# Two transformer layers with convolution, pooling and three attention kinds

A Trainium2 kernel in raw Bass, and a series of changes to it. Each change is traced through the code, then its result is given.

Each phase is a projection whose weights are streamed in chunks of four 128-row tiles. The sync queue loads a chunk into one of four `raw` slots, the scalar engine copies it to `w_hi` in `split_hi`, the vector engine writes the remainder to `w_lo` in `split_lo`, and the tensor engine accumulates three products per tile in `proj`. The two splits run three chunks ahead of the matmuls, ordered by `raw_loaded`, `hi_ready`, `lo_ready` and `chunk_used`. Attention runs beside the projections: each engine's `heads_step` issues a step for a given part (`v`, `q`, `k`, `w`, `x`) and chunk, and `last_heads_step` finishes the last two groups beside the first `out2` pair. Counting semaphores such as `attended`, `att_sq_ready`, `att_stat_done`, `att_root_ready` and `heads_done` order these steps across engines.

## The inputs

The reference program's inputs, by name, type and shape:

~~~text
x: float32 [1, 256, 2048]
mem: float32 [1, 256, 2048]
g_mix: float32 [1, 2048]
g_mem: float32 [1, 2048]
w_in: float32 [1, 2048, 3584]
conv_w: float32 [1, 3, 768]
pool_w: float32 [1, 4, 192, 192]
pool_scale: float32 [1, 768]
w_kv: float32 [1, 2048, 1024]
w_out: float32 [1, 2048, 2048]
g_ffn: float32 [1, 2048]
w_up: float32 [1, 2048, 11264]
ffn_conv_w: float32 [1, 3, 11264]
ffn_conv_b: float32 [1, 11264]
w_down: float32 [1, 5632, 2048]
g_final: float32 [2048]
norm_attn_2: float32 [1, 2048]
w_in_2: float32 [1, 2048, 6144]
lambda_qk_2: float32 [1, 4, 64]
subln_2: float32 [1, 128]
w_out_2: float32 [1, 2048, 2048]
norm_ffn_2: float32 [1, 2048]
w_gate_2: float32 [1, 2048, 5632]
w_up_2: float32 [1, 2048, 5632]
w_down_2: float32 [1, 5632, 2048]
norm_final_2: float32 [2048]
~~~

## The kernel

This version passes the check below. Parts that the changes do not touch are left out, as marked.

~~~python
import math
from contextlib import ExitStack
import numpy as np
import concourse.bass as bass
from concourse import mybir
F32, F32R = mybir.dt.float32, mybir.dt.float32r
ACT, ALU, AX = mybir.ActivationFunctionType, mybir.AluOpType, mybir.AxisListType
P = 128
S = 256
D = 2048
KT = D // P
FF = 5632
FT = FF // P
N_HEADS_X = 4
N_HEADS_A = 8
N_HEADS_B = 8
RING = 4
CHUNK_K = 4
PAIR = 2 * P
LOOKAHEAD = 3
WINDOWS = (2, 4, 8, 16)
GROUP = 192
PAD = max(WINDOWS)
ROT_A, ROT_B = 32, 16
LAM_INIT = 0.8 - 0.6 * math.exp(-0.3 * 0)
EPS, SUBLN_EPS = 1e-6, 1e-5
Z_CB, Z_CC, Z_CX, Z_PV, Z_Q, Z_K, Z_V = 0, 6, 12, 18, 24, 28, 32
Z_INVCNT, Z_POOLW = 36, 40
POOL_BLOCKS = [(h, a, b) for h in range(2) for b in range(3) for a in range(3) if abs(a - b) < 2]
POOL_PARTS = [[(0, 128, 0)], [(0, 64, 0), (64, 128, 1)], [(0, 128, 1)],
              [(0, 128, 2)], [(0, 64, 2), (64, 128, 3)], [(0, 128, 3)]]
class Phase:
    def __init__(self, name, k_tiles, pairs, kind):
        self.name, self.k_tiles, self.pairs, self.kind = name, k_tiles, pairs, kind
        self.chunks = k_tiles // CHUNK_K
        self.order = (0, 2, 3, 1) if name in ("out1", "out2") else tuple(range(self.chunks))
def phases():
    out = [Phase("kv", KT, 4, "z"), Phase("in1", KT, 14, "z"), Phase("out1", KT, 8, "res"),
           Phase("up1", KT, 44, "ffn"), Phase("down1", FT, 8, "res2"), Phase("in2", KT, 24, "z"),
           Phase("out2", KT, 8, "res"), Phase("up2", KT, 44, "glu"), Phase("down2", FT, 8, "last")]
    chunk = pair = 0
    res, glu = KT, 0
    slot = [0] * RING
    for n, ph in enumerate(out):
        ph.index = n
        ph.chunk0, ph.pair0, ph.slot0 = chunk, pair, list(slot)
        ph.res0, ph.glu0 = res, glu
        ph.slot_uses = [len(range(s, ph.chunks, RING)) for s in range(RING)]
        chunk += ph.pairs * ph.chunks
        pair += ph.pairs
        slot = [a + ph.pairs * b for a, b in zip(slot, ph.slot_uses)]
        res += ph.pairs if ph.kind in ("res", "res2", "last") else 0
        glu += ph.pairs // 2 if ph.kind in ("ffn", "glu") else 0
    return out
IN1_ORDER = [Z_Q // 2, Z_Q // 2 + 1] + [Z_PV // 2 + t for t in range(3)] + \
            [base // 2 + t for t in range(3) for base in (Z_CC, Z_CX, Z_CB)]
HEADS_AT = {2: [(0, "v")], 3: [(0, "q")], 4: [(0, "k")], 5: [(0, "w"), (1, "v")], 6: [(1, "q")], 7: [(1, "k")], 8: [(1, "w")]}
POOL_AT = {4: 0, 5: 1, 6: 2, 7: 3, 9: 4, 10: 5}
CONV_AT = {8: 0, 11: 1, 13: 2}
POOL_MM_AT = 12
class Heads:
    def __init__(self, t, kind, zq, zk, zv, mix, sub=None):
        self.t, self.kind, self.zq, self.zk, self.zv, self.mix, self.sub = t, kind, zq, zk, zv, mix, sub
        self.comps = 2 if kind == "B" else 1
    def number(self, h):
        return 2 * self.t + h
def heads_x(t):
    return Heads(t, "X", Z_Q + 2 * t, Z_K + 2 * t, Z_V + 2 * t, 12 + 2 * t)
def heads_b(g):
    return Heads(2 + 2 * g, "B", 0, 2, 4, 8 + 2 * g, 2 * g)
def heads_a(g):
    return Heads(3 + 2 * g, "A", 6, 8, 10, 2 * g)
def heads_beside(at):
    if at is None or at == "tail":
        return []
    if isinstance(at, int):
        return [(heads_x(t), part) for t, part in HEADS_AT.get(at, [])]
    m, g = at
    first = isinstance(g, int) and g == 0
    out = []
    if m < 3 and not first:
# ... lines 82 to 88 left out
    def __init__(self):
        self.base, self.local, self.start = 0, 0, 0
    def step(self):
        self.local += 1
        return self.base + self.local
    def now(self):
        return self.base + self.local
    def enter(self, i, first, per):
        self.start = self.base + self.local
        self.base, self.local = self.start + (i - first) * per, 0
    def leave(self, first, end, per):
        assert self.local == per, (self.local, per)
        self.base, self.local = self.start + (end - first) * per, 0
def build(nc, xT, memT, w_kv, w_in, w_out, w_up, w_down, w_in_2, w_out_2, w_up_2, w_gate_2, w_down_2,
          gains, conv_w, pool_w, pool_scale, ffn_conv_w, ffn_conv_b, lambda_qk, subln,
          ident_c, logc_c, ropea_c, ropeb_c, invcnt_c, outT):
    PH = phases()
    by_name = {ph.name: ph for ph in PH}
    ctx = ExitStack()
    with ctx:
        def sem(name):
            return ctx.enter_context(nc.semaphore(name))
        def sb(name, shape, dt=F32):
            return ctx.enter_context(nc.sbuf_tensor(name, shape, dt))
# ... lines 113 to 148 left out
        with ExitStack() as mixer:
            z = mixer.enter_context(nc.sbuf_tensor("z", [P, 48, S], F32))
            mixs = mixer.enter_context(nc.sbuf_tensor("mixs", [P, KT, 2, S], F32R))
            sc = mixer.enter_context(nc.sbuf_tensor("sc", [P, 2, 2, 2, S], F32))
        acts = sb("acts", [P, FT, 2, S], F32R)
        proj = ctx.enter_context(nc.psum_tensor("proj", [P, 4, 512], F32))
        misc = ctx.enter_context(nc.psum_tensor("misc", [P, 4, 512], F32))
# ... lines 156 to 178 left out
        probs_turned, probs_copied, attended, att_sq_ready, att_stat_done, att_root_ready, att_y_ready, att_hi_ready = sem("probs_turned"), sem("probs_copied"), sem("attended"), sem("att_sq_ready"), sem("att_stat_done"), sem("att_root_ready"), sem("att_y_ready"), sem("att_hi_ready")
        moving = {"kv": mixs, "in1": xs, "out1": mixs, "up1": xs, "down1": acts, "in2": xs, "out2": mixs, "up2": xs, "down2": acts}
        gain_row = {"x": 0, "mem": 1, "out1": 2, "out2": 5, "down1": 7}
        N_BLOCK, N_FINAL = 3, 6
        inputs = {"kv": (mixs_ready, 0, 2), "in1": (xs_ready, 0, 2), "up1": (xs_ready, 8, 2), "down1": (acts_ready, 0, 2),
                  "in2": (xs_ready, 16, 2), "up2": (xs_ready, 24, 2), "down2": (acts_ready, FT // 2, 2)}
        def weight_columns(ph, i, a, at):
# ... lines 186 to 192 left out
            if ph.name == "up2":
                return (w_gate_2, w_up_2)[a], PAIR * i
            w = {"kv": w_kv, "in1": w_in, "out1": w_out, "down1": w_down, "in2": w_in_2, "out2": w_out_2, "down2": w_down_2}[ph.name]
            return w, PAIR * (2 * i + a)
        POOLW_LOADS = 16 * (1 + sum(max(a * P, g * GROUP) < min((a + 1) * P, (g + 1) * GROUP) and
                                    max(b * P, g * GROUP) < min((b + 1) * P, (g + 1) * GROUP)
                                    for _, a, b in POOL_BLOCKS for g in range(2)))
        def z_pair(ph, q, at):
            if ph.name == "kv":
                return Z_K + 2 * q
            return 2 * IN1_ORDER[at] if ph.name == "in1" else 2 * at[0]
        norms = ["kv", "in1", "up1", "in2", "up2"]
        NORMS = len(norms) + 1
        def q_is(i, a, q):
            return isinstance(i, int) and 2 * i + a == q
        def final_pair(ph, i, a):
            return isinstance(i, int) and 2 * i + a == ph.pairs - 1
        def chunk_index(ph, q, c):
            return ph.chunk0 + q * ph.chunks + c
        def wait_slot(eng, ph, q, c, semaphore):
            back = LOOKAHEAD if c < LOOKAHEAD else RING
            n = chunk_index(ph, q, c) - back + 1
            if not isinstance(n, int) or n > 0:
                eng.wait_ge(semaphore, n)
        def ahead(ph, q, c):
            if c + LOOKAHEAD < ph.chunks:
                return q, c + LOOKAHEAD
            if ph is PH[-1] and isinstance(q, int) and q == ph.pairs - 1:
                return None
            return q + 1, c + LOOKAHEAD - ph.chunks
        block = ctx.enter_context(nc.Block())
        @block.gpsimd
# ... lines 225 to 239 left out
        def _(sp):
# ... lines 241 to 243 left out
            def load_pair(ph, i, a, at=None):
                w, col = weight_columns(ph, i, a, at)
                q = 2 * i + a
                for c in range(ph.chunks):
                    wait_slot(sp, ph, q, c, lo_ready)
                    sp.dma_start(raw[:, c % RING, :, :],
                                 w[512 * ph.order[c]:512 * ph.order[c] + 512, bass.ds(col, PAIR)].rearrange("(k p) n -> p k n", p=P)
                                 ).then_inc(raw_loaded[c % RING], 16)
            for ph in PH:
                if ph.name == "kv":
# ... lines 254 to 260 left out
                    for i in range(1, ph.pairs // 2):
                        load_pair(ph, i, 0)
                        load_pair(ph, i, 1)
                elif ph.name == "in1":
                    for n in range(ph.pairs):
                        load_pair(ph, n // 2, n % 2, n)
                elif ph.name == "in2":
                    with sp.Fori(1, ph.pairs // 6 + 1) as turn:
                        for m in range(6):
# ... lines 270 to 279 left out
        def _(pe):
            def project_pair(ph, i, a, first=False, at=None):
                q, mv = 2 * i + a, moving[ph.name]
                for c in range(ph.chunks):
                    s = c % RING
                    for heads, part in heads_beside(at):
# ... lines 286 to 290 left out
                    pe.wait_ge(lo_ready, chunk_index(ph, q, c) + 1)
                    if first and ph.name == "out1":
                        pe.wait_ge(mixs_ready, 8 + 5 + c // 3)
                        pe.wait_ge(heads_done, N_HEADS_X)
                    elif first and ph.name == "out2":
                        pe.wait_ge(heads_done, N_HEADS_X + N_HEADS_A + N_HEADS_B - (2 if c < 3 else 0))
                    elif first:
                        ready, before, each = inputs[ph.name]
                        pe.wait_ge(ready, before + each * (c + 1))
                    if c == 0 and not (isinstance(q, int) and ph.pair0 + q < 2):
                        pe.wait_ge(bank_free, ph.pair0 + q - 1)
                    for j in range(2):
                        out = proj[:, 2 * a + j, 0:S]
                        for kk in range(CHUNK_K):
                            k = CHUNK_K * ph.order[c] + kk
                            hi, lo = w_hi[:, s, kk, P * j:P * j + P], w_lo[:, s, kk, P * j:P * j + P]
                            nc.tensor.matmul(out, hi, mv[:, k, 0, :], start=(c == 0 and kk == 0), stop=False)
                            nc.tensor.matmul(out, hi, mv[:, k, 1, :], start=False, stop=False)
                            last = nc.tensor.matmul(out, lo, mv[:, k, 0, :], start=False, stop=(c == ph.chunks - 1 and kk == CHUNK_K - 1))
                    last.then_inc(chunk_used, 1)
            def token_sums(n, sums, sums_g=None):
                pe.wait_ge(ssum_ready, n)
                for out, s in ((stat, sums), (stat_g, sums_g)):
                    if s is not None:
                        nc.tensor.matmul(out, ones[:], s[:, 0, :], start=True, stop=False)
                        last = nc.tensor.matmul(out, ones[:], s[:, 1, :], start=False, stop=True)
                last.then_inc(stat_done, 1)
            def pool_products():
                pe.wait_ge(poolw_loaded, POOLW_LOADS)
                for t in range(6):
# ... lines 321 to 326 left out
                    if t % 2:
                        last.then_inc(pool_mm_done, 1)
            def score(hd, h):
                n = hd.number(h)
                if hd.kind == "X":
                    pe.wait_ge(bank_free, by_name["in1"].pair0 + hd.t + 1)
                else:
                    pe.wait_ge(roped, 2 * (hd.t - 1))
                if not (isinstance(n, int) and n == 0):
                    pe.wait_ge(scores_read, n)
                rows = P // hd.comps
                for c in range(hd.comps):
                    for t in range(2):
                        last = nc.tensor.matmul(scores[:, c, t, :], z[rows * c:rows * c + rows, hd.zq + h, P * t:P * t + P],
                                                z[rows * c:rows * c + rows, hd.zk + h, :], start=True, stop=True)
                last.then_inc(scored, 1)
            def turn_v(hd):
                if hd.kind != "X":
                    pe.wait_ge(bank_free, by_name["in2"].pair0 + 3 * (hd.t - 1))
                if not (isinstance(hd.t, int) and hd.t == 0):
                    pe.wait_ge(probs_copied, 2 * hd.t)
                for h in range(2):
                    for m in range(2):
                        last = nc.tensor.transpose(v_ps[:, h, m, :], z[:, hd.zv + h, P * m:P * m + P], ident[:])
                last.then_inc(v_turned, 1)
            def turn_probs(hd, h):
                n = hd.number(h)
                pe.wait_ge(probs_ready, n + 1)
                if h == 0:
                    pe.wait_ge(v_copied, hd.t + 1)
                else:
                    pe.wait_ge(probs_copied, n)
                for m in range(2):
                    for t in range(2):
                        last = nc.tensor.transpose(probs_t[:, m, P * t:P * t + P], sc[:, h, 0, t, P * m:P * m + P], ident[:])
                last.then_inc(probs_turned, 1)
            def weigh(hd, h):
                n = hd.number(h)
                pe.wait_ge(probs_copied, n + 1)
                if h == 1 and hd.kind == "B":
                    pe.wait_ge(att_root_ready, hd.sub + 1)
                elif not (isinstance(n, int) and n == 0):
                    pe.wait_ge(heads_done, n)
                for m in range(2):
                    last = nc.tensor.matmul(o_ps, v_sb[:, h, m, :], pT[:, m, :], start=(m == 0), stop=(m == 1))
                last.then_inc(attended, 1)
            def head_sums(hd, h):
                pe.wait_ge(att_sq_ready, hd.sub + h + 1)
                nc.tensor.matmul(head_stat, ones[:], ysq, start=True, stop=True).then_inc(att_stat_done, 1)
            def heads_step(hd, part, c):
                if (part, c) == ("v", 3):
                    score(hd, 0)
                if (part, c) == ("q", 1):
                    score(hd, 1)
                if (part, c) == ("q", 2):
                    turn_v(hd)
                if (part, c) == ("k", 0):
                    turn_probs(hd, 0)
                if (part, c) == ("k", 2):
                    weigh(hd, 0)
                    turn_probs(hd, 1)
                if hd.kind == "B":
                    if (part, c) == ("w", 0):
                        head_sums(hd, 0)
                    if (part, c) == ("w", 2):
                        weigh(hd, 1)
                    if (part, c) == ("x", 0):
                        head_sums(hd, 1)
                elif (part, c) == ("w", 1):
                    weigh(hd, 1)
            def last_heads_step(c):
                a, b = heads_a(3), heads_b(3)
                if c == 0:
                    head_sums(b, 1)
                    score(a, 1)
                    turn_v(a)
                if c == 1:
                    turn_probs(a, 0)
                if c == 2:
                    weigh(a, 0)
                    turn_probs(a, 1)
                if c == 3:
                    weigh(a, 1)
            pe.wait_ge(consts_ready, 1)
            for ph in PH:
                place = {"in1": 0, "in2": (0, 0), "out2": "tail"}.get(ph.name)
                project_pair(ph, 0, 0, first=True, at=place)
                if ph.name in norms:
                    token_sums(norms.index(ph.name) + 1, a_gate if ph.name == "kv" else ssum,
                               ssum_g if ph.name == "in2" else None)
                if ph.name == "in1":
                    pe.wait_ge(tables_loaded, 16 * (len(tables) - 1))
                    for n in range(1, ph.pairs):
                        project_pair(ph, n // 2, n % 2, at=n)
                elif ph.name == "in2":
                    for m in range(1, 6):
                        project_pair(ph, m // 2, m % 2, at=(m, 0))
                    with pe.Fori(1, ph.pairs // 6) as g:
                        for m in range(6):
                            project_pair(ph, 3 * g + m // 2, m % 2, at=(m, g))
                else:
                    project_pair(ph, 0, 1)
                    with pe.Fori(1, ph.pairs // 2) as i:
                        project_pair(ph, i, 0)
                        project_pair(ph, i, 1)
            token_sums(NORMS, ssum)
        @block.scalar
        def _(act):
            def split_hi(ph, i, a, c):
                if (at := ahead(ph, 2 * i + a, c)) is None:
                    return
                q, c = at
                s = c % RING
                act.wait_ge(raw_loaded[s], 16 * (ph.slot0[s] + q * ph.slot_uses[s] + c // RING + 1))
                wait_slot(act, ph, q, c, chunk_used)
                nc.scalar.activation(w_hi[:, s, :, :], raw[:, s, :, :], ACT.Copy).then_inc(hi_ready, 1)
            def norm_input(src, tile, dst, row):
                nc.scalar.activation(sq[:], src, ACT.Square)
                for j in range(2):
                    last = nc.scalar.activation(dst[:, bass.ds(tile + j, 1), 0, :], src[:, j:j + 1, :], ACT.Copy,
                                                scale=gain[:, row, bass.ds(tile + j, 1)])
                last.then_inc(res_hi_ready, 1)
            def prepare(n, src, loaded, dst, row, sq_free):
                act.wait_ge(loaded[n // 2], 16)
                if sq_free is not None:
                    act.wait_ge(*sq_free)
                norm_input(src[:, 2 * n:2 * n + 2, :], 2 * n, dst, row)
            def root(n):
                act.wait_ge(stat_done, n)
                nc.scalar.activation(rt[:], stat, ACT.Sqrt, bias=eps[:, 0:1], scale=1.0 / D).then_inc(root_ready, 1)
# ... lines 457 to 490 left out
            def conv_tap(t):
                act.wait_ge(conv_g_ready, t + 1)
                for j in range(2):
                    last = nc.scalar.activation(silu[:, j, :], u[:, j, 2:2 + S], ACT.Copy, scale=cw[:, 2, 2 * t + j:2 * t + j + 1])
                last.then_inc(conv_tap_ready, 1)
            def conv_hi(t):
                act.wait_ge(conv_p_ready, t + 1)
                nc.scalar.activation(mixs[:, Z_CB + 2 * t:Z_CB + 2 * t + 2, 0, :], silu[:], ACT.Copy).then_inc(conv_hi_ready, 1)
            def pool_out():
                for m in range(3):
                    act.wait_ge(pool_mm_done, m + 1)
                    for j in range(2):
                        t = 2 * m + j
                        last = nc.scalar.activation(mixs[:, 6 + t, 0, :], misc[:, m, S * j:S * j + S], ACT.Copy, scale=pscale[:, t:t + 1])
                    last.then_inc(pool_hi_ready, 1)
            def copy_v(hd):
                act.wait_ge(v_turned, hd.t + 1)
                if not (isinstance(hd.t, int) and hd.t == 0):
                    act.wait_ge(attended, 2 * hd.t)
                nc.scalar.activation(v_sb[:], v_ps, ACT.Copy).then_inc(v_copied, 1)
            def exps(hd, h):
                act.wait_ge(max_ready, hd.number(h) + 1)
                for c in range(hd.comps):
                    for t in range(2):
                        m = 2 * c + t
                        last = nc.scalar.activation(sc[:, h, c, t, :], sc[:, h, c, t, :], ACT.Exp, bias=neg_max[:, h, m:m + 1],
                                                    scale=1.0, accum_out=den[:, h, m:m + 1])
                last.then_inc(exp_ready, 1)
            def copy_probs(hd, h):
                n = hd.number(h)
                act.wait_ge(probs_turned, n + 1)
                if not (isinstance(n, int) and n == 0):
                    act.wait_ge(attended, n)
                nc.scalar.activation(pT[:], probs_t, ACT.Copy).then_inc(probs_copied, 1)
            def head_out(hd, h):
                n = hd.number(h)
                act.wait_ge(attended, n + 1)
                if hd.kind != "B":
                    nc.scalar.activation(mixs[:, bass.ds(hd.mix + h, 1), 0, :], o_ps.unsqueeze(1), ACT.Copy).then_inc(att_hi_ready, 1)
                    return
                act.wait_ge(heads_done, n)
                nc.scalar.activation(y_sb, o_ps, ACT.Copy)
                nc.scalar.activation(ysq, o_ps, ACT.Square).then_inc(att_sq_ready, 1)
            def head_root(hd, h):
                act.wait_ge(att_stat_done, hd.sub + h + 1)
                nc.scalar.activation(rt[:], head_stat, ACT.Sqrt, bias=eps[:, 1:2], scale=1.0 / P).then_inc(att_root_ready, 1)
            def head_hi(hd, h):
                act.wait_ge(att_y_ready, hd.sub + h + 1)
                nc.scalar.activation(mixs[:, bass.ds(hd.mix + h, 1), 0, :], y_sb.unsqueeze(1), ACT.Copy).then_inc(att_hi_ready, 1)
            def heads_step(hd, part, c):
                if (part, c) == ("q", 1):
                    exps(hd, 0)
                if (part, c) == ("q", 3):
                    copy_v(hd)
                if (part, c) == ("k", 0):
                    exps(hd, 1)
                if (part, c) == ("k", 1):
                    copy_probs(hd, 0)
                if (part, c) == ("k", 3):
                    head_out(hd, 0)
                    copy_probs(hd, 1)
                if hd.kind == "B":
                    if (part, c) == ("w", 1):
                        head_root(hd, 0)
                    if (part, c) == ("w", 2):
                        head_hi(hd, 0)
                    if (part, c) == ("w", 3):
                        head_out(hd, 1)
                    if (part, c) == ("x", 1):
                        head_root(hd, 1)
                    if (part, c) == ("x", 2):
                        head_hi(hd, 1)
                elif (part, c) == ("w", 2):
                    head_out(hd, 1)
            def last_heads_step(c):
                a, b = heads_a(3), heads_b(3)
                if c == 0:
                    exps(a, 0)
                    head_root(b, 1)
                    copy_v(a)
                if c == 1:
                    exps(a, 1)
                    head_hi(b, 1)
                    copy_probs(a, 0)
                if c == 2:
                    head_out(a, 0)
                    copy_probs(a, 1)
                if c == 3:
                    head_out(a, 1)
            kv = by_name["kv"]
            act.wait_ge(gain_loaded, 16)
            act.wait_ge(consts_ready, 1)
            for c in range(-LOOKAHEAD, 0):
                split_hi(kv, 0, 0, c)
                for n in (2 * (c + LOOKAHEAD), 2 * (c + LOOKAHEAD) + 1):
                    prepare(n, z, mem_loaded, mixs, gain_row["mem"], (mixs_ready, n) if n else None)
            for n in (6, 7):
                prepare(n, z, mem_loaded, mixs, gain_row["mem"], (mixs_ready, n))
            def slot(ph, i, a, before, at=None):
                for c in range(ph.chunks):
                    if before is not None and c < 4:
                        leave(c, *before)
                    if ph.name == "kv" and c in (1, 2):
                        n = 2 * (2 * i + a) + c - 1
                        prepare(n, x, x_loaded, xs, gain_row["x"], (xs_ready, n) if n else (mixs_ready, 8))
                    if ph.name == "in1":
                        if c == 1 and at in CONV_AT:
                            conv_tap(CONV_AT[at])
                        if c == 3 and at in CONV_AT and at != ph.pairs - 1:
                            conv_hi(CONV_AT[at])
                        if c == 1 and at == POOL_MM_AT:
                            pool_out()
                    if ph.name == "out1" and at == "end of conv" and c == 0:
                        conv_hi(2)
                    if ph.name == "in2" and isinstance(at[1], int) and at == (0, 0) and c == 2:
                        act.wait_ge(lam_ready, 1)
                        nc.scalar.activation(lam_sum[:], lam_sum[:], ACT.Exp).then_inc(lam_exp_ready, 1)
                    for hd, part in heads_beside(None if at == "end of conv" else at):
                        heads_step(hd, part, c)
                    if at == "tail":
                        last_heads_step(c)
                    split_hi(ph, i, a, c)
            before = None
            for ph in PH:
                last_i = ph.pairs // 2 - 1
# ... lines 616 to 622 left out
                if ph.name == "in2":
# ... lines 624 to 631 left out
                    continue
                slot(ph, 0, 0, before, {"out1": "end of conv", "out2": "tail"}.get(ph.name))
                if ph.name == "kv":
                    for i in range(last_i):
# ... lines 636 to 648 left out
        def _(dve):
            chain = Chain()
            def step(ins):
                ins.then_inc(vector_step, 1)
                dve.wait_ge(vector_step, chain.step())
            def over(t, n, rows=P):
                return t[0:rows, :].unsqueeze(1).broadcast_to([rows, n, S])
            def split_lo(ph, i, a, c):
                if (at := ahead(ph, 2 * i + a, c)) is None:
                    return
                q, c = at
                dve.wait_ge(hi_ready, chunk_index(ph, q, c) + 1)
                s = c % RING
                nc.vector.tensor_tensor(w_lo[:, s, :, :], raw[:, s, :, :], w_hi[:, s, :, :].bitcast(F32), ALU.subtract).then_inc(lo_ready, 1)
            def add_squares(sums, final, both=False):
                ins = nc.vector.tensor_tensor(sums[:], sums[:], sq[:], ALU.add)
                if both:
                    step(ins)
                    ins = nc.vector.tensor_tensor(ssum_g[:], ssum_g[:], sq_g[:], ALU.add)
                if final:
                    ins.then_inc(ssum_ready, 1)
                else:
                    step(ins)
            def norm_input_lo(n, src, tile, dst, row, sums, ready, final, both=False):
                dve.wait_ge(res_hi_ready, n + 1)
                add_squares(sums, final, both)
                for j in range(2):
                    last = nc.vector.scalar_tensor_tensor(
                        dst[:, bass.ds(tile + j, 1), 1, :], src[:, j:j + 1, :], gain[:, row, bass.ds(tile + j, 1)],
                        dst[:, bass.ds(tile + j, 1), 0, :].bitcast(F32), ALU.mult, ALU.subtract)
                last.then_inc(ready, 1)
            def reciprocal_root(n, dst):
                dve.wait_ge(root_ready, n)
                step(nc.vector.reciprocal(dst, rt[:]))
            def root_number(ph):
                return norms.index(ph.name) + 1 + (ph.name == "up2")
            def norm_of_norm():
                reciprocal_root(norms.index("in2") + 1, r_x[:])
                step(nc.vector.tensor_tensor(sq_g[:, 0, :], stat_g, r_x[:], ALU.mult))
                nc.vector.tensor_tensor(sq_g[:, 0, :], sq_g[:, 0, :], r_x[:], ALU.mult).then_inc(mean_g_ready, 1)
                reciprocal_root(norms.index("in2") + 2, r[:])
                step(nc.vector.tensor_tensor(r[:], r[:], r_x[:], ALU.mult))
            def scale_x(pair):
                for j in range(2):
                    last = nc.vector.scalar_tensor_tensor(x[:, bass.ds(2 * pair + j, 1), :], x[:, bass.ds(2 * pair + j, 1), :],
                                                          gain[:, N_BLOCK, bass.ds(2 * pair + j, 1)], over(r_x, 1), ALU.mult, ALU.mult)
                step(last)
            def leave(stage, ph, i, a, at=None):
                q = 2 * i + a
                banks = proj[:, 2 * a:2 * a + 2, 0:S]
                if stage == 0:
                    if q_is(i, a, 0) and ph.name == "in2":
                        norm_of_norm()
                    elif q_is(i, a, 0) and ph.name in norms:
                        reciprocal_root(root_number(ph), r_mem if ph.name == "kv" else r[:])
                    dve.wait_ge(chunk_used, chunk_index(ph, q + 1, 0))
# ... lines 705 to 742 left out
            def conv_g(t):
                nc.vector.tensor_tensor(u[:, :, 2:2 + S], z[:, Z_CC + 2 * t:Z_CC + 2 * t + 2, :], z[:, Z_CX + 2 * t:Z_CX + 2 * t + 2, :],
                                        ALU.mult).then_inc(conv_g_ready, 1)
            def conv_taps(t):
                dve.wait_ge(conv_tap_ready, t + 1)
                for tap in (1, 0):
                    for j in range(2):
                        last = nc.vector.scalar_tensor_tensor(silu[:, j, :], u[:, j, tap:tap + S], cw[:, tap, 2 * t + j:2 * t + j + 1],
                                                              silu[:, j, :], ALU.mult, ALU.add)
                    step(last)
            def conv_gate(t):
                nc.vector.tensor_tensor(silu[:], silu[:], z[:, Z_CB + 2 * t:Z_CB + 2 * t + 2, :], ALU.mult).then_inc(conv_p_ready, 1)
            def conv_lo(t):
                dve.wait_ge(conv_hi_ready, t + 1)
                nc.vector.tensor_tensor(mixs[:, 2 * t:2 * t + 2, 1, :], silu[:], mixs[:, 2 * t:2 * t + 2, 0, :].bitcast(F32),
                                        ALU.subtract).then_inc(mixs_ready, 1)
# ... lines 759 to 771 left out
            def pool_out():
                for m in range(3):
                    dve.wait_ge(pool_hi_ready, m + 1)
                    for j in range(2):
                        t = 2 * m + j
                        last = nc.vector.scalar_tensor_tensor(mixs[:, 6 + t, 1, :], misc[:, m, S * j:S * j + S], pscale[:, t:t + 1],
                                                              mixs[:, 6 + t, 0, :].bitcast(F32), ALU.mult, ALU.subtract)
                    last.then_inc(mixs_ready, 1)
            def rope(hd, tiles, n):
                rows, table, half = (P, ropeb, ROT_B // 2) if hd.kind == "B" else (ROT_A, ropea, ROT_A // 2)
                zt, kept, turned = z[0:rows, tiles:tiles + 2, :], sq_g[0:rows], sq[0:rows]
                nc.vector.tensor_tensor(kept, zt, over(table[:, 0, :], 2, rows), ALU.mult)
                step(nc.vector.stream_shuffle(turned, zt, [k + half if k < half else k - half if k < 2 * half else k for k in range(32)]))
                step(nc.vector.tensor_tensor(turned, turned, over(table[:, 1, :], 2, rows), ALU.mult))
                nc.vector.tensor_tensor(zt, kept, turned, ALU.add).then_inc(roped, 1)
                dve.wait_ge(roped, 2 * (hd.t - 2) + n + 1)
            def maxima(hd, h):
                n, scale = hd.number(h), (P // hd.comps) ** -0.5
                dve.wait_ge(scored, n + 1)
                if not (isinstance(n, int) and n < 2):
                    dve.wait_ge(probs_turned, n - 1)
                for c in range(hd.comps):
                    if hd.kind == "A":
                        last = nc.vector.scalar_tensor_tensor(sc[:, h, c], scores[:, c], scale, logc[:], ALU.mult, ALU.add)
                    else:
                        last = nc.vector.tensor_scalar(sc[:, h, c], scores[:, c], scale, None, ALU.mult)
                last.then_inc(scores_read, 1)
                dve.wait_ge(scores_read, n + 1)
                for c in range(hd.comps):
                    last = nc.vector.reduce_max(neg_max[:, h, 2 * c:2 * c + 2], sc[:, h, c], AX.X, negate=True)
                last.then_inc(max_ready, 1)
            def normalise(hd, h):
                dve.wait_ge(exp_ready, hd.number(h) + 1)
                step(nc.vector.reciprocal(rden[:, h, 0:2 * hd.comps], den[:, h, 0:2 * hd.comps]))
                if hd.comps == 2:
                    step(nc.vector.tensor_scalar(rden[:, h, 2:4], rden[:, h, 2:4], neg_lam[:, 0:1], None, ALU.mult))
                for t in range(2):
                    last = nc.vector.tensor_scalar(sc[:, h, 0, t, :], sc[:, h, 0, t, :], rden[:, h, t:t + 1], None, ALU.mult)
                if hd.comps == 2:
                    step(last)
                    for t in range(2):
                        last = nc.vector.scalar_tensor_tensor(sc[:, h, 0, t, :], sc[:, h, 1, t, :], rden[:, h, 2 + t:3 + t], sc[:, h, 0, t, :],
                                                              ALU.mult, ALU.add)
                last.then_inc(probs_ready, 1)
            def head_norm(hd, h):
                dve.wait_ge(att_root_ready, hd.sub + h + 1)
                step(nc.vector.reciprocal(r_sub[:], rt[:]))
                nc.vector.scalar_tensor_tensor(y_sb, y_sb, sg[:, 0:1], r_sub[:], ALU.mult, ALU.mult).then_inc(att_y_ready, 1)
            def head_lo(hd, h):
                n, src = hd.number(h), y_sb if hd.kind == "B" else o_ps
                dve.wait_ge(att_hi_ready, n + 1)
                mix = bass.ds(hd.mix + h, 1)
                nc.vector.tensor_tensor(mixs[:, mix, 1, :], src.unsqueeze(1), mixs[:, mix, 0, :].bitcast(F32), ALU.subtract).then_inc(heads_done, 1)
            def heads_step(hd, part, c):
                if (part, c) == ("q", 0):
                    maxima(hd, 0)
                if (part, c) == ("q", 2):
                    maxima(hd, 1)
                if (part, c) == ("q", 3):
                    normalise(hd, 0)
                if (part, c) == ("k", 1):
                    normalise(hd, 1)
                if hd.kind == "B":
                    if (part, c) == ("w", 1):
                        head_norm(hd, 0)
                    if (part, c) == ("w", 2):
                        head_lo(hd, 0)
                    if (part, c) == ("x", 1):
                        head_norm(hd, 1)
                    if (part, c) == ("x", 2):
                        head_lo(hd, 1)
                elif (part, c) in (("k", 3), ("w", 2)):
                    head_lo(hd, 0 if part == "k" else 1)
            def last_heads_step(c):
                a, b = heads_a(3), heads_b(3)
                if c == 0:
                    maxima(a, 0)
                    head_norm(b, 1)
                    maxima(a, 1)
                if c == 1:
                    normalise(a, 0)
                    head_lo(b, 1)
                    normalise(a, 1)
                if c == 2:
                    head_lo(a, 0)
                if c == 3:
                    head_lo(a, 1)
            def take_lambda():
                dve.wait_ge(lam_loaded, 16)
                step(nc.vector.tensor_tensor(lam[:, 0:4:2, :], lam[:, 0:4:2, :], lam[:, 1:4:2, :], ALU.mult))
                nc.vector.tensor_reduce(lam_sum[:], lam[:, 0:4:2, :], AX.X, ALU.add).then_inc(lam_ready, 1)
                step(nc.vector.tensor_scalar(sg[:], sg[:], 1.0 - LAM_INIT, None, ALU.mult))
                dve.wait_ge(lam_exp_ready, 1)
                step(nc.vector.tensor_tensor(neg_lam[:], lam_sum[:, 1:2], lam_sum[:, 0:1], ALU.subtract))
                step(nc.vector.tensor_scalar(neg_lam[:], neg_lam[:], -LAM_INIT, None, ALU.add))
            nc.vector.memset(ones[:], 1.0)
            nc.vector.memset(eps[:, 0:1], EPS)
            nc.vector.memset(eps[:, 1:2], SUBLN_EPS)
            nc.vector.memset(u[:, :, 0:2], 0.0).then_inc(taps_ready, 1)
            step(nc.vector.memset(ssum[:], 0.0))
            nc.vector.memset(a_gate[:], 0.0).then_inc(consts_ready, 1)
            dve.wait_ge(consts_ready, 1)
            dve.wait_ge(gain_loaded, 16)
            step(nc.vector.tensor_tensor(gain[:, 7, :], gain[:, N_BLOCK, :], gain[:, 4, :], ALU.mult))
            kv = by_name["kv"]
            def prepare_mem(n):
                norm_input_lo(n, z[:, 2 * n:2 * n + 2, :], 2 * n, mixs, gain_row["mem"], a_gate, mixs_ready, n == KT // 2 - 1)
            for c in range(-LOOKAHEAD, 0):
                split_lo(kv, 0, 0, c)
                for n in (2 * (c + LOOKAHEAD), 2 * (c + LOOKAHEAD) + 1):
                    prepare_mem(n)
            for n in (6, 7):
                prepare_mem(n)
            def slot(ph, i, a, before, at=None):
                for c in range(ph.chunks):
                    if before is not None and c < 4:
                        leave(c, *before)
                    if ph.name == "kv" and c in (1, 2):
                        n = 2 * (2 * i + a) + c - 1
                        norm_input_lo(KT // 2 + n, x[:, 2 * n:2 * n + 2, :], 2 * n, xs, gain_row["x"], ssum, xs_ready, n == KT // 2 - 1)
                    if ph.name == "in1":
                        in1_step(at, c)
                    if ph.name == "in2":
                        in2_step(*at, c)
# ... lines 896 to 920 left out
            def in2_step(m, g, c):
                hd = (heads_b if m < 3 else heads_a)(g)
                if m % 3 in (1, 2) and c == 1 + (m % 3 == 1):
                    dve.wait_ge(bank_free, by_name["in2"].pair0 + 6 * g + m)
                    rope(hd, hd.zq if m % 3 == 1 else hd.zk, m % 3 - 1)
                if m in (1, 4) and c == 3:
                    scale_x(2 * g + m // 4)
                if isinstance(g, int) and (m, g, c) == (0, 0, 2):
                    take_lambda()
            before = None
            for ph in PH:
# ... lines 932 to 941 left out
                if ph.name == "in2":
# ... lines 943 to 952 left out
                    continue
                slot(ph, 0, 0, before, {"out1": "end of conv", "out2": "tail"}.get(ph.name))
                if ph.kind in ("res", "res2", "last"):
                    nc.vector.memset(ssum_g[:], 0.0)
# ... lines 957 to 985 left out
    def rope(rot, rows, period):
        f = np.float32
        inv = (f(500000.0) ** (-np.arange(0, rot, 2, dtype=f) / f(rot))).astype(f)
        ang = (np.arange(S, dtype=f)[:, None] * inv[None, :]).astype(f)
        c, s = np.cos(ang).T, np.sin(ang).T
        out = np.zeros((rows, 2, S), f)
        out[:, 0, :] = 1.0
        for o in range(0, rows, period):
            out[o:o + rot, 0] = np.concatenate([c, c])
            out[o:o + rot, 1] = np.concatenate([-s, s])
        return out
# ... lines 997 to 1001 left out
def kernel(**inputs):
# ... lines 1003 to 1005 left out
    def per_partition(w, tiles):
        w = w.reshape(w.shape[:-1] + (tiles, P))
        return np.ascontiguousarray(np.moveaxis(w, -1, 0))
# ... lines 1009 to 1022 left out
    args = {n: nc.dram_tensor("in_" + n, v.shape, mybir.dt.from_np(v.dtype), kind="ExternalInput").ap() for n, v in given.items()}
    args["outT"] = nc.dram_tensor("outT", (D, S), F32, kind="ExternalOutput").ap()
# ... lines 1025 to 1028 left out
~~~

## The check

Each version is built for the chip and then run in the instruction-level simulator with its race detector on. The run must end, and the outputs must be finite and agree with the reference within bounds. A version can fail by a data race (a PSUM bank conflict among them), a semaphore race, a deadlock, NaN or inf, wrong values, a read of memory that it has not written, or a refusal by the build. The simulator fills memory that was never written with NaN and refuses most reads of bytes that still belong to an earlier tile.

## Change 1, to the kernel above

~~~diff
--- before.py
+++ after.py
@@ -550,17 +550,17 @@
                     head_out(hd, 0)
                     copy_probs(hd, 1)
                 if hd.kind == "B":
-                    if (part, c) == ("w", 1):
+                    if (part, c) == ("w", 2):
                         head_root(hd, 0)
-                    if (part, c) == ("w", 2):
+                    if (part, c) == ("w", 3):
                         head_hi(hd, 0)
-                    if (part, c) == ("w", 3):
+                    if (part, c) == ("x", 0):
                         head_out(hd, 1)
-                    if (part, c) == ("x", 1):
+                    if (part, c) == ("x", 2):
                         head_root(hd, 1)
-                    if (part, c) == ("x", 2):
+                    if (part, c) == ("x", 3):
                         head_hi(hd, 1)
-                elif (part, c) == ("w", 2):
+                elif (part, c) == ("w", 3):
                     head_out(hd, 1)
             def last_heads_step(c):
                 a, b = heads_a(3), heads_b(3)
~~~

The change moves the scalar engine's later head steps, `head_root`, `head_hi` and the second `head_out`, one chunk later each, so the second `head_out` of kind B falls at `("x", 0)`. Two things are to be checked: whether `head_out(hd, 1)` is issued for every B group, `heads_b(3)` included, before its `att_sq_ready` count is awaited, and whether the unmoved vector waits on `att_root_ready` and `att_hi_ready` close no cycle through `split_lo`.

`heads_beside` returns `[]` for `"tail"`, so beside the first `out2` pair only `last_heads_step` runs attention steps. It spells out part `"x"` of `heads_b(3)`: `head_sums(b, 1)` on the tensor engine, `head_root(b, 1)` and `head_hi(b, 1)` on the scalar engine. `head_out(b, 1)` is not among them, and `("x", 0)` is now the only place that issues it for kind B. `att_sq_ready` gets two counts from each of groups 0 to 2 and one from `head_out(b, 0)` at `("k", 3)`: seven.

Vector `head_norm(hd, 0)` and `head_lo(hd, 0)` now wait for scalar steps at `("w", 2)` and `("w", 3)`. To get there the scalar engine's `split_hi` needs the tensor engine past chunks `("w", 1)` and `("w", 2)`, whose `split_lo` ran at `("k", 2)` and `("k", 3)`. No cycle closes there.

In the tail `head_sums(b, 1)` awaits 6 + 1 + 1 = 8 on `att_sq_ready`, which stays at 7. The scalar engine stops in `head_root(b, 1)` on `att_stat_done` 8, and the vector engine in `head_norm(b, 1)` on `att_root_ready` 8. No remaining instruction can run: a deadlock.

Verdict: it deadlocks.

Result: the version deadlocked.

~~~text
DeadlockException: Deadlock detected!
simulate(): machine quiescent with 12 timeline(s) still parked — deadlock:
  The program has branches, so an instruction said to be still to come may never run.
  Core 0: PE is stuck at I-6599 (Matmult, kernel.py:375): att_sq_ready (Sem158) is 7 and must be >= 8. Everything found on this core that adds to it has run; ACT I-10375 (Activation, kernel.py:533) is the last in program order.
  Core 0: ACT is stuck at I-10434 (Activation, kernel.py:536): att_stat_done (Sem159) is 7 and must be >= 8. PE I-6599 (Matmult, kernel.py:375) would add 1, but PE is stuck at it.
[cut]
~~~

## Change 2, to the kernel above

~~~diff
--- before.py
+++ after.py
@@ -386,13 +386,13 @@
                     weigh(hd, 0)
                     turn_probs(hd, 1)
                 if hd.kind == "B":
-                    if (part, c) == ("w", 0):
+                    if (part, c) == ("w", 1):
                         head_sums(hd, 0)
-                    if (part, c) == ("w", 2):
+                    if (part, c) == ("w", 3):
                         weigh(hd, 1)
-                    if (part, c) == ("x", 0):
+                    if (part, c) == ("x", 1):
                         head_sums(hd, 1)
-                elif (part, c) == ("w", 1):
+                elif (part, c) == ("w", 2):
                     weigh(hd, 1)
             def last_heads_step(c):
                 a, b = heads_a(3), heads_b(3)
~~~

The change moves the tensor engine's `head_sums` and second `weigh` one chunk later in parts `w` and `x`, leaving the scalar and vector schedules alone. Two things are to be checked: whether the scalar waits on `att_stat_done` and `attended` are met before the delayed `split_hi` starves the tensor engine, and whether `head_stat` and `o_ps` are written only after their earlier readers finish, including beside the next heads' `score`.

`ahead` makes each slot split the chunk three further on, so when the scalar engine stands in `head_root(hd, 0)` at `("w", 1)`, the slots behind it have covered chunks through `("w", 3)`. The tensor engine needs no chunk past `("w", 1)` there, and its `att_sq_ready` count came at `("k", 3)`. For `attended`, `weigh(hd, 1)` at `("w", 3)` needs `probs_copied` from `("k", 3)` and `att_root_ready` from `("w", 1)`; other kinds need `heads_done` from `("k", 3)`. `head_sums(hd, 1)` at `("x", 1)` needs the count given at `("w", 3)`. All precede the scalar waits.

`head_out` reads `o_ps` twice, and `att_sq_ready` sits on the second read; the Trainium skill's "PSUM — Partial Sum Buffer" gives a strict FIFO and an increment on completion. `head_sums` writes `head_stat` only after it. The second B `weigh` writes `o_ps` after `att_root_ready`, behind the read of `head_stat`. Every other `weigh` after the first awaits `heads_done` for all earlier heads. `score` writes `scores` behind `scores_read`; the kernel already leaves it unordered with `head_out`, so the delay puts no new pair on a bank.

Verdict: it passes the check.

Result: the version passed the check.

## Change 3, on top of change 2

~~~diff
--- before.py
+++ after.py
@@ -380,9 +380,9 @@
                     score(hd, 1)
                 if (part, c) == ("q", 2):
                     turn_v(hd)
-                if (part, c) == ("k", 0):
+                if (part, c) == ("k", 1):
                     turn_probs(hd, 0)
-                if (part, c) == ("k", 2):
+                if (part, c) == ("k", 3):
                     weigh(hd, 0)
                     turn_probs(hd, 1)
                 if hd.kind == "B":
@@ -397,9 +397,9 @@
             def last_heads_step(c):
                 a, b = heads_a(3), heads_b(3)
                 if c == 0:
+                    turn_v(a)
+                    score(a, 1)
                     head_sums(b, 1)
-                    score(a, 1)
-                    turn_v(a)
                 if c == 1:
                     turn_probs(a, 0)
                 if c == 2:
@@ -544,30 +544,31 @@
                     copy_v(hd)
                 if (part, c) == ("k", 0):
                     exps(hd, 1)
-                if (part, c) == ("k", 1):
+                if (part, c) == ("k", 2):
                     copy_probs(hd, 0)
-                if (part, c) == ("k", 3):
+                if (part, c) == ("w", 0):
                     head_out(hd, 0)
                     copy_probs(hd, 1)
                 if hd.kind == "B":
-                    if (part, c) == ("w", 1):
+                    if (part, c) == ("w", 2):
                         head_root(hd, 0)
-                    if (part, c) == ("w", 2):
+                    if (part, c) == ("w", 3):
                         head_hi(hd, 0)
-                    if (part, c) == ("w", 3):
+                    if (part, c) == ("x", 0):
                         head_out(hd, 1)
-                    if (part, c) == ("x", 1):
+                    if (part, c) == ("x", 2):
                         head_root(hd, 1)
-                    if (part, c) == ("x", 2):
+                    if (part, c) == ("x", 3):
                         head_hi(hd, 1)
-                elif (part, c) == ("w", 2):
+                elif (part, c) == ("w", 3):
                     head_out(hd, 1)
             def last_heads_step(c):
                 a, b = heads_a(3), heads_b(3)
                 if c == 0:
+                    head_out(b, 1)
                     exps(a, 0)
+                    copy_v(a)
                     head_root(b, 1)
-                    copy_v(a)
                 if c == 1:
                     exps(a, 1)
                     head_hi(b, 1)
@@ -832,22 +833,22 @@
                 if (part, c) == ("k", 1):
                     normalise(hd, 1)
                 if hd.kind == "B":
-                    if (part, c) == ("w", 1):
+                    if (part, c) == ("w", 2):
                         head_norm(hd, 0)
-                    if (part, c) == ("w", 2):
+                    if (part, c) == ("w", 3):
                         head_lo(hd, 0)
-                    if (part, c) == ("x", 1):
+                    if (part, c) == ("x", 2):
                         head_norm(hd, 1)
-                    if (part, c) == ("x", 2):
+                    if (part, c) == ("x", 3):
                         head_lo(hd, 1)
-                elif (part, c) in (("k", 3), ("w", 2)):
-                    head_lo(hd, 0 if part == "k" else 1)
+                elif (part, c) in (("w", 0), ("w", 3)):
+                    head_lo(hd, 0 if c == 0 else 1)
             def last_heads_step(c):
                 a, b = heads_a(3), heads_b(3)
                 if c == 0:
                     maxima(a, 0)
+                    maxima(a, 1)
                     head_norm(b, 1)
-                    maxima(a, 1)
                 if c == 1:
                     normalise(a, 0)
                     head_lo(b, 1)
~~~

The change moves many attention steps on the tensor, scalar and vector engines one chunk later and reorders `last_heads_step`, adding `head_out(b, 1)` there. Two things are to be checked: whether `head_out(hd, 1)` runs exactly once per B group, the tail's call covering `heads_b(3)`, and whether the new order of `turn_v(a)`, `score(a, 1)` and `head_sums(b, 1)` agrees with the scalar and vector waits without a cycle.

Scalar `heads_step` calls the second B `head_out` at `("x", 0)`. `heads_beside("tail")` returns `[]`, and `last_heads_step`, which does part `"x"` of `heads_b(3)`, now holds `head_out(b, 1)`. `att_sq_ready` gets two counts from each of groups 0 to 2, one from `head_out(b, 0)` at `("w", 0)` and one in the tail. That is 8, the 6 + 1 + 1 that `head_sums(b, 1)` awaits, with one call each.

`turn_v(a)` awaits `probs_copied` 18, given at `("w", 0)`, and `bank_free` for all 24 `in2` pairs. In the version it starts from, chunk 0's `split_hi` stood behind `copy_v(a)` and so behind that wait, and `split_lo` needs `split_hi`; stage 0 of `leave`, which opens the slot, must therefore supply it.

`score(a, 1)` awaits `scores_read` 19 from `maxima(a, 0)`, and `maxima(a, 1)` awaits that score. `head_out(b, 1)` awaits `attended` 18 and `heads_done` 17, both from `in2`; `exps(a, 0)` awaits `maxima(a, 0)`; `copy_v(a)` awaits `turn_v(a)`. Then `head_sums(b, 1)`, `head_root(b, 1)` and `head_norm(b, 1)` follow in turn. Each of these waits points backwards, so the tail forms no cycle. In the loop every moved wait is met by a step of an earlier chunk, except that `head_norm` and `head_lo` on the vector engine wait for a scalar step of their own chunk.

Verdict: it passes the check.

Result: the version passed the check.

## Change 4, to the kernel above

~~~diff
--- before.py
+++ after.py
@@ -33,7 +33,7 @@
     def __init__(self, name, k_tiles, pairs, kind):
         self.name, self.k_tiles, self.pairs, self.kind = name, k_tiles, pairs, kind
         self.chunks = k_tiles // CHUNK_K
-        self.order = (0, 2, 3, 1) if name in ("out1", "out2") else tuple(range(self.chunks))
+        self.order = (2, 3, 0, 1) if name in ("out1", "out2") else tuple(range(self.chunks))
 def phases():
     out = [Phase("kv", KT, 4, "z"), Phase("in1", KT, 14, "z"), Phase("out1", KT, 8, "res"),
            Phase("up1", KT, 44, "ffn"), Phase("down1", FT, 8, "res2"), Phase("in2", KT, 24, "z"),
~~~

The change makes `out1` and `out2` take their contraction chunks in the order 2, 3, 0, 1 instead of 0, 2, 3, 1. Two things are to be checked: whether the `mixs_ready` and `heads_done` thresholds, which depend on position `c`, cover every `mixs` tile read at that position, and whether the weight rows fetched by `load_pair` match the `k` tiles that `project_pair` multiplies.

For `out1` the tensor engine awaits `mixs_ready` at `8 + 5 + c // 3`, which is 13 at positions 0, 1 and 2 and 14 at position 3, with `heads_done` at 4 throughout. Chunk 1, tiles 4 to 7, keeps position 3. Chunks 2, 3 and 0 only exchange positions that share a threshold, so each waits for the same counts as in the kernel above.

For `out2` the first three positions await `heads_done` 20 - 2 = 18. The two heads still outstanding are numbers 18 and 19, `heads_a(3)`, whose `mix` is 6: tiles 6 and 7, in chunk 1. Chunks 2 and 3 hold the B tiles 8 to 15, and chunk 0 holds tiles 0 to 3 of `heads_a(0)` and `heads_a(1)`; all are written by count 18.

`load_pair` fetches rows from `512 * ph.order[c]`, and its rearrangement puts row `512 * order + 128 * kk + p` at partition `p`, index `kk`. `project_pair` uses `k = CHUNK_K * ph.order[c] + kk`, whose first row is the same `512 * order + 128 * kk`. `start` and `stop` follow position `c`, so each sum still opens and closes once, with its terms reordered.

Verdict: it passes the check.

Result: the version passed the check.

## Change 5, on top of change 3

~~~diff
--- before.py
+++ after.py
@@ -565,10 +565,9 @@
             def last_heads_step(c):
                 a, b = heads_a(3), heads_b(3)
                 if c == 0:
-                    head_out(b, 1)
                     exps(a, 0)
+                    head_root(b, 1)
                     copy_v(a)
-                    head_root(b, 1)
                 if c == 1:
                     exps(a, 1)
                     head_hi(b, 1)
~~~

The change removes `head_out(b, 1)` from the scalar engine's `last_heads_step` and puts `head_root(b, 1)` ahead of `copy_v(a)`. Two things are to be checked: whether `head_out(hd, 1)` for `heads_b(3)` is issued elsewhere, so that `head_sums(b, 1)` gets its `att_sq_ready` count, and whether `copy_v(a)` waiting behind `head_root(b, 1)` closes no cycle with `turn_v(a)`, `score(a, 1)` and `head_sums(b, 1)`.

In this version scalar `heads_step` issues the second B `head_out` only at `("x", 0)`. `heads_beside("tail")` returns `[]`, so beside the first `out2` pair nothing but `last_heads_step` stands for part `"x"` of `heads_b(3)`, and its `head_out(b, 1)` line is gone. `att_sq_ready` gets two counts from each of groups 0 to 2 and one from `head_out(b, 0)` at `("w", 0)`: 7. `head_sums(b, 1)` awaits `hd.sub + h + 1`, which is 6 + 1 + 1 = 8.

`copy_v(a)` gives `v_copied`, which the tensor engine awaits in `turn_probs(a, 0)` at `c == 1`. None of `turn_v(a)`, `score(a, 1)` and `head_sums(b, 1)` awaits it, so placing it behind `head_root(b, 1)` closes no cycle by itself.

The missing count decides. The tensor engine cannot issue the matmul of `head_sums(b, 1)`, so `att_stat_done` stays at 7. The scalar engine passes `exps(a, 0)` and stops in `head_root(b, 1)`, which needs 8. The vector engine passes both `maxima` calls and stops in `head_norm(b, 1)` on `att_root_ready` 8. No later `split_lo` raises `lo_ready`, the loads stop too, and the kernel deadlocks.

Verdict: it deadlocks.

Result: the version deadlocked.

~~~text
DeadlockException: Deadlock detected!
simulate(): machine quiescent with 22 timeline(s) still parked — deadlock:
  core 0 I-10434: parked on SemWait { wait: SyncWait { sync_type: semaphore, id: 159, ant_name: Some("att_stat_done"), wait_mode: sem_ge_imm, wait_value: Some(8), wait_reg: None }, receive_overhead_ns: 8 }
  core 0 I-10436: parked on DeviceAcquire { device: Engine { engine: Activation, component: WAIT_STAGE }, role: OTHER, parts: DeviceParts { mask: 65535, mode: 0 } }
  core 0 I-13167: parked on SemWait { wait: SyncWait { sync_type: semaphore, id: 160, ant_name: Some("att_root_ready"), wait_mode: sem_ge_imm, wait_value: Some(8), wait_reg: None }, receive_overhead_ns: 7 }
  core 0 I-13169: parked on DeviceAcquire { device: Engine { engine: DVE, component: WAIT_STAGE }, role: OTHER, parts: DeviceParts { mask: 65535, mode: 0 } }
[cut]
~~~
